# A change to a kernel

A Trainium2 kernel in Tile for eight cores. Each change is traced through the code before it is run; then its result is given, and at the end why.

## The inputs

From the reference program:

~~~python
D_MODEL = 1024
BATCH = 1
SEQ = 2048
DEPTH = 1
CHUNK = 64
QBLOCK = 128
HEAD_DIM = 64
MIX_WIDTH = D_MODEL
A_HEADS = 4
A_WIDTH = A_HEADS * 2 * HEAD_DIM
B_HEADS = 8
B_WIDTH = B_HEADS * HEAD_DIM
IN_WIDTH = 6 * 512
D_FF = ((8 * D_MODEL // 3 + 255) // 256) * 256
PLE_DIM = 256
ROPE_THETA = 10000.0
LN_EPS = 1e-5
DEEPNORM_ALPHA = (2.0 * DEPTH) ** 0.25
DEEPNORM_BETA = (8.0 * DEPTH) ** -0.25
kernel_name = "hymba_diff_stickbreak_deepnorm_encoder"
_first_inputs = setup_float32
_narrow_inputs = setup_float32
~~~

The reference program's inputs, by name, type and shape, before any split over the cores:

~~~text
x: bfloat16 [1, 2048, 1024]
p: bfloat16 [1, 1, 2048, 256]
ln_emb_g: bfloat16 [1024]
ln_emb_b: bfloat16 [1024]
w_in: bfloat16 [1, 1024, 3072]
lam_q1: bfloat16 [1, 64]
lam_k1: bfloat16 [1, 64]
lam_q2: bfloat16 [1, 64]
lam_k2: bfloat16 [1, 64]
subln_g: bfloat16 [1, 128]
w_out: bfloat16 [1, 1024, 1024]
ln1_g: bfloat16 [1, 1024]
ln1_b: bfloat16 [1, 1024]
w_ffn_gate: bfloat16 [1, 1024, 2816]
w_ffn_up: bfloat16 [1, 1024, 2816]
w_ffn_down: bfloat16 [1, 2816, 1024]
ln2_g: bfloat16 [1, 1024]
ln2_b: bfloat16 [1, 1024]
w_ple_gate: bfloat16 [1, 1024, 1024]
b_ple_gate: bfloat16 [1, 1024]
w_ple_proj: bfloat16 [1, 256, 1024]
ln3_g: bfloat16 [1, 1024]
ln3_b: bfloat16 [1, 1024]
~~~

## The kernel

This version passes the check below.

~~~python
import numpy as np
import ml_dtypes
from concourse import mybir
import concourse.bass as bass
from concourse.libnrt import PhysicalAddress, get_dma_mask_from_physical, logical_to_physical_core_id
BF = mybir.dt.bfloat16
F16 = mybir.dt.float16
F32 = mybir.dt.float32
ACT = mybir.ActivationFunctionType
ALU = mybir.AluOpType
AX = mybir.AxisListType
ENG = mybir.EngineType
ALPHA = 2.0 ** 0.25
EPS = 1e-5
GROUPS = [list(range(8))]
NEG = -1e30
def input_shard_spec():
    return {}
def _consts():
    P = 128
    ident = np.eye(P)
    rot = np.zeros((P, P))
    for d in range(32):
        rot[64 + d + 32, 64 + d] = -1.0
        rot[64 + d, 64 + d + 32] = 1.0
    kk, qq = np.meshgrid(np.arange(P), np.arange(P), indexing="ij")
    late = np.where(kk >= qq, NEG, 0.0)
    mq = np.zeros((P, P))
    mq[64, 0:64] = NEG
    mk = np.zeros((P, P))
    mk[64, 64:128] = 1.0
    cb = np.concatenate([ident, rot, late, mq, mk], axis=1).astype(ml_dtypes.bfloat16)
    ntri = np.where(kk >= qq, -1.0, 0.0)
    sel = np.zeros((16, 16))
    for b in range(16):
        sel[b, 0:b] = 1.0
    ch = np.concatenate([ntri, np.broadcast_to(sel.reshape(1, -1), (P, 256))], axis=1).astype(np.float16)
    ksel = np.zeros((64, 2048))
    for b in range(16):
        ksel[b, b * 128:(b + 1) * 128] = -1.0
        ksel[32 + b, b * 128:(b + 1) * 128] = -1.0
    inv = (1.0 / (np.float32(10000.0) ** (np.arange(0, 64, 2, dtype=np.float32) / np.float32(64)))).astype(np.float32)
    ang = np.arange(2048, dtype=np.float32)[:, None] * inv[None, :]
    ang = np.concatenate([ang, ang], axis=-1).T
    cs = np.stack([np.cos(ang), np.sin(ang)], axis=1)
    return cb, ch, ksel.astype(ml_dtypes.bfloat16), cs.astype(ml_dtypes.bfloat16)
def _merge(*gens):
    state = [[g, n, 0] for g, n in gens]
    while state:
        s = min(state, key=lambda s: (s[2] + 0.5) / s[1])
        try:
            next(s[0])
            s[2] += 1
        except StopIteration:
            state.remove(s)
def _run(gen):
    for _ in gen:
        pass
def kernel(tc, ins, outs):
    nc = tc.nc
    with tc.manual_schedule(engines={ENG.PE, ENG.Activation, ENG.DVE, ENG.Pool, ENG.SP}):
        _body(tc, nc, ins, outs[0])
def _body(tc, nc, ins, out):
    cb_np, ch_np, ks_np, cs_np = _consts()
    cb_d = nc.inline_tensor(cb_np, name="cst_b")
    ch_d = nc.inline_tensor(ch_np, name="cst_h")
    ks_d = nc.inline_tensor(ks_np, name="cst_ks")
    cs_d = nc.inline_tensor(cs_np, name="cst_cs")
    with (
        tc.sbuf_pool(name="cp", bufs=1) as cp,
        tc.sbuf_pool(name="sm", bufs=2) as sm,
        tc.sbuf_pool(name="wa", bufs=1, side="right") as wa,
        tc.psum_pool(name="pp", bufs=6) as pp,
        tc.psum_pool(name="pa", bufs=1) as pa,
    ):
        wb_cm = tc.sbuf_pool(name="wb", bufs=1, side="right")
        wb = wb_cm.__enter__()
        wk_cm = tc.sbuf_pool(name="wk", bufs=4, side="right")
        wk = wk_cm.__enter__()
        hp_cm = tc.sbuf_pool(name="hp", bufs=1, side="right")
        hp = hp_cm.__enter__()
        rp_cm = tc.sbuf_pool(name="rp", bufs=2, side="right")
        rp = rp_cm.__enter__()
        hq_cm = tc.sbuf_pool(name="hq", bufs=1)
        hq = hq_cm.__enter__()
        def bank():
            return pp.tile([128, 512], F32, name="s", tag="s")
        def bankb():
            return pp.tile([128, 8, 128], BF, name="sb", tag="s")
        def acc(j):
            return pa.tile([128, 512], F32, name=f"acc{j}")
        def load(t, src):
            nc.sync.dma_start(out=t, in_=src)
        def flat(name):
            return ins[name][0, :] if len(ins[name].shape) == 2 else ins[name][:]
        def bcast(t, name):
            load(t, flat(name).rearrange("(o n) -> o n", o=1).partition_broadcast(128))
            return t
        pid = nc.sync.partition_id()
        mhalf = cp.tile([128, 4], F32, name="mhalf")
        nc.gpsimd.memset(mhalf[:], -0.5)
        warm = sm.tile([128, 1], F32, name="warm", bufs=1)
        nc.scalar.activation(warm[:], mhalf[:, 0:1], ACT.Softplus)
        cb = cp.tile([128, 5, 128], BF, name="cb")
        ident, rotm, smask, mqm, mkm = (cb[:, i] for i in range(5))
        PN = (("ln_emb_g", 8), ("ln_emb_b", 8), ("ln1_g", 8), ("ln1_b", 8), ("ln2_g", 8), ("ln2_b", 8), ("subln_g", 1))
        pcb = cp.tile([128, 49], BF, name="pcb")
        pcf = cp.tile([128, 49], F32, name="pcf")
        cols = {}
        o = 0
        for n, w in PN:
            cols[n] = pcf[:, o:o + w]
            o += w
        xs = [hq.tile([128, 1024], BF, name=f"x{t}") for t in range(2)]
        for t, lo, n in ((0, 0, 512), (0, 512, 512), (1, 0, 1024)):
            if t:
                load(cb[:].rearrange("p a b -> p (a b)"), cb_d[:, :])
            load(xs[t][:, lo:lo + n], ins["x"][0, bass.ds(pid * 128 + t * 1024, 128), lo:lo + n])
        for i in range(2):
            load(pcb[:, 8 * i:8 * i + 8], flat(PN[i][0]).rearrange("(k p) -> p k", p=128))
        wi = hp.tile([128, 8, 448], BF, name="wi")
        wv = ins["w_in"][0].rearrange("(k p) n -> p k n", p=128)
        for o, s, w in ((0, pid * 64 + 1536, 64), (64, pid * 64, 64), (128, pid * 64 + 2048, 64), (192, pid * 64 + 512, 64)):
            load(wi[:, :, o:o + w], wv[:, :, bass.ds(s, w)])
        K4 = wa.tile([128, 4, 2048], BF, name="K4")
        KA, KB, QA, QB = (K4[:, i] for i in range(4))
        cs = hq.tile([128, 2, 2048], BF, name="cs")
        ch = wb.tile([128, 384], F16, name="ch")
        ntri = ch[:, 0:128]
        dum = hq.tile([128, 512], BF, name="dum")
        nc.vector.memset(dum[:], 0.0)
        def spin(n):
            ps = bank()
            for _ in range(n):
                nc.tensor.matmul(ps[:], lhsT=dum[:, 0:128], rhs=dum[:], start=True, stop=True)
        def ln_stat(y, js, st):
            for j in js:
                nc.vector.bn_stats(out=st[:, j, :], in_=y[:, j * 512:(j + 1) * 512])
        def ln_rs(st):
            mv = sm.tile([128, 2], F32, name="mv")
            nc.vector.bn_aggr(out=mv[:], in_=st.rearrange("p a b -> p (a b)"))
            rs = sm.tile([128, 1], F32, name="rs")
            nc.gpsimd.tensor_scalar(out=rs[:], in0=mv[:, 1:2], scalar1=EPS, scalar2=None, op0=ALU.add)
            nc.gpsimd.tensor_tensor(out=rs[:], in0=rs[:], in1=mhalf[:, 0:1], op=ALU.pow)
            return mv, rs
        def ln_apply(y, mv, rs, pool, name):
            xh = pool.tile([128, 1024], BF, name=name)
            for j in range(2):
                sl = slice(j * 512, (j + 1) * 512)
                nc.vector.tensor_scalar(out=xh[:, sl], in0=y[:, sl], scalar1=mv[:, 0:1], scalar2=rs[:], op0=ALU.subtract, op1=ALU.mult)
            return xh
        def new_st():
            return sm.tile([128, 2, 6], F32, name="st")
        def half_T(xh, h, dst, g, b, on_act):
            ps = bankb()
            for k in range(4):
                kt = h * 4 + k
                nc.tensor.transpose(ps[:, k], xh[:, kt * 128:(kt + 1) * 128], ident)
            for k in range(4):
                kt = h * 4 + k
                if on_act[k]:
                    nc.scalar.activation(dst[:, k, :], ps[:, k], ACT.Identity, bias=b[:, kt:kt + 1], scale=g[:, kt:kt + 1])
                else:
                    nc.vector.tensor_scalar(out=dst[:, k, :], in0=ps[:, k], scalar1=g[:, kt:kt + 1], scalar2=b[:, kt:kt + 1], op0=ALU.mult, op1=ALU.add)
        def transposed(xh, dsts, g, b):
            for h in range(2):
                half_T(xh, h, dsts[h], g, b, (h == 1,) * 4)
        PIECES = (((0, 1), (1, 1), (2, 2), (4, 2), (6, 2)), ((0, 4), (4, 4)))
        xhs, hos, has = [], [], []
        for t in range(2):
            hos.append([hq.tile([128, w, 128], BF, name=f"ho{t}{q}") for q, (_, w) in enumerate(PIECES[t])])
            has.append([hp.tile([128, 8, w, 128], BF, name=f"ha{t}{q}") for q, (_, w) in enumerate(PIECES[t])])
        def hall(t, r, kt):
            for q, (k0, w) in enumerate(PIECES[t]):
                if k0 <= kt < k0 + w:
                    return has[t][q][:, r, kt - k0, :]
        def view(a):
            return a[:].rearrange("p r k f -> p r (k f)")
        spin(8)
        def after_send(ap):
            nc.gpsimd.memset(ap, 0.0)
        sent = {}
        def embed(cc, t):
            st = new_st()
            ln_stat(xs[t], (0, 1), st)
            mv, rs = ln_rs(st[:])
            if t == 0:
                nc.vector.tensor_copy(pcf[:, 0:16], pcb[:, 0:16])
            xhs.append(ln_apply(xs[t], mv, rs, hq, f"xh{t}"))
            yield
            pst = [bankb() for j in range(2)]
            for q, (k0, w) in enumerate(PIECES[t]):
                for kt in range(k0, k0 + w):
                    nc.tensor.transpose(pst[q % 2][:, kt], xhs[t][:, kt * 128:(kt + 1) * 128], ident)
            for q, (k0, w) in enumerate(PIECES[t]):
                for kt in range(k0, k0 + w):
                    src, g, b = pst[q % 2][:, kt], cols["ln_emb_g"][:, kt:kt + 1], cols["ln_emb_b"][:, kt:kt + 1]
                    if q % 2 == 0:
                        nc.vector.tensor_scalar(out=hos[t][q][:, kt - k0, :], in0=src, scalar1=g, scalar2=b, op0=ALU.mult, op1=ALU.add)
                    else:
                        nc.scalar.activation(hos[t][q][:, kt - k0, :], src, ACT.Identity, bias=b, scale=g)
            for q in range(len(PIECES[t])):
                sem = cc.sems[len(sent)]
                inc = cc.remote_dma_broadcast_einops(view(has[t][q]), hos[t][q][:].rearrange("p k f -> p (k f)"), remote_sem=sem, repeat="R p f -> S p R f")
                sent[t, q] = (sem, inc)
            if t == 0:
                after_send(cs[64:128, 0, 0:1])
            yield
        def arrive(cc, t, q):
            sem, inc = sent[t, q]
            cc.wait_inc(sem, inc, acquire=[view(has[t][q])])
        def qk_mm(ps, c, qk, kts):
            r0 = (c % 2) * 4
            for kt in kts:
                nc.tensor.matmul(ps[:], lhsT=wi[:, kt, qk * 128:qk * 128 + 128], rhs=hall(c // 2, slice(r0, r0 + 4), kt),
                                 start=(kt == 0), stop=(kt == 7))
        pss = [acc(0), acc(1), bank(), bank()]
        def qk_first(cc, q):
            arrive(cc, 0, q)
            k0, w = PIECES[0][q]
            for n in range(4):
                qk_mm(pss[n], n // 2, n % 2, range(k0, k0 + w))
        with tc.collective(replica_groups=GROUPS, shared_outs=[view(a) for h in has for a in h], sems=7) as cc:
            e0, e1 = embed(cc, 0), embed(cc, 1)
            _run(e0)
            spin(10)
            next(e1)
            qk_first(cc, 0)
            qk_first(cc, 1)
            _run(e1)
            qk_first(cc, 2)
            qk_first(cc, 3)
            arrive(cc, 0, 4)
            for q in range(2):
                arrive(cc, 1, q)
        for j in range(2):
            load(cs[64:128, j, 0:1024], cs_d[:, j, 0:1024])
        after_send(cs[64:128, 0, 1024:1025])
        for j in range(2):
            load(cs[64:128, j, 1024:2048], cs_d[:, j, 1024:2048])
        for o, s, w in ((256, pid * 64 + 2560, 64), (320, (pid // 2) * 128 + 1024, 128)):
            load(wi[:, :, o:o + w], wv[:, :, bass.ds(s, w)])
        after_send(KB[64:128, 0:1])
        load(KB[64:128, :], ks_d[:, :])
        load(ch[:], ch_d[:, :])
        o = 0
        for n, w in PN:
            if o >= 16:
                load(pcb[:, o:o + w], flat(n).rearrange("(k p) -> p k", p=128))
            o += w
        bcs = hq.tile([128, 2, 1024], BF, name="bcs")
        bcast(bcs[:, 0], "ln_emb_g")
        bcast(bcs[:, 1], "ln_emb_b")
        bc1 = cp.tile([128, 2, 1024], BF, name="bc1")
        bcast(bc1[:, 0], "ln1_g")
        bcast(bc1[:, 1], "ln1_b")
        lams = sm.tile([128, 4, 64], BF, name="lams", bufs=1)
        for i, n in enumerate(("lam_q1", "lam_k1", "lam_q2", "lam_k2")):
            load(lams[:, i], ins[n][0:1, :].partition_broadcast(128))
        nc.gpsimd.memset(KA[0:64, :], 0.0)
        nc.gpsimd.memset(KA[0:1, :], 1.0)
        c2 = wb.tile([128, 16, 128], BF, name="c2")
        nc.gpsimd.memset(c2[:], 0.0)
        V = wb.tile([128, 16, 193], BF, name="V")
        nc.gpsimd.memset(V[:, :, 192:193], 1.0)
        def resid(r, xh, g, b):
            nc.gpsimd.tensor_tensor(out=r[:], in0=xh[:], in1=g, op=ALU.mult)
            nc.gpsimd.tensor_tensor(out=r[:], in0=r[:], in1=b, op=ALU.add)
            return r
        hres = [cp.tile([128, 1024], BF, name=f"hres{t}") for t in range(2)]
        def qk_out(ps, c, qk):
            sl = slice(c * 512, (c + 1) * 512)
            tmp = rp.tile([128, 512], BF, name="qkraw", bufs=4)
            nc.scalar.activation(tmp[:], ps[:], ACT.Copy, scale=0.125 if qk == 0 else 1.0)
            nc.gpsimd.tensor_copy((QB, KB)[qk][0:64, sl], tmp[0:64, :])
            t1 = rp.tile([128, 512], BF, name="ropet1")
            (nc.gpsimd if c > 1 else nc.vector).tensor_tensor(out=t1[64:128, :], in0=tmp[64:128, :], in1=cs[64:128, 0, sl], op=ALU.mult)
            return tmp, t1
        def qk_rope(tmp, t1, c, qk):
            sl = slice(c * 512, (c + 1) * 512)
            rp_ = bank()
            nc.tensor.matmul(rp_[:], lhsT=rotm, rhs=tmp[:], start=True, stop=True)
            t2 = rp.tile([128, 512], BF, name="ropet2")
            nc.vector.tensor_tensor(out=t2[64:128, :], in0=rp_[64:128, :], in1=cs[64:128, 1, sl], op=ALU.mult)
            nc.vector.tensor_tensor(out=(QA, KA)[qk][64:128, sl], in0=t1[64:128, :], in1=t2[64:128, :], op=ALU.add)
        def qk_second():
            late = []
            for c in (2, 3):
                for qk in range(2):
                    ps = acc(qk)
                    qk_mm(ps, c, qk, range(0, 4))
                    yield
                    qk_mm(ps, c, qk, range(4, 8))
                    late.append((*qk_out(ps, c, qk), c, qk))
                    if len(late) > 1:
                        qk_rope(*late.pop(0))
                    yield
            yield
            while late:
                qk_rope(*late.pop(0))
        def v_block(blk, j=0, on_act=True):
            t, r = blk // 8, blk % 8
            ps = acc(j)
            for kt in range(8):
                nc.tensor.matmul(ps[:, 0:192], lhsT=hall(t, r, kt), rhs=wi[:, kt, 256:448], start=(kt == 0), stop=(kt == 7))
            if on_act:
                nc.scalar.activation(V[:, blk, 0:192], ps[:, 0:192], ACT.Copy)
            else:
                nc.vector.tensor_copy(V[:, blk, 0:192], ps[:, 0:192])
        sps = [(wa if c == 3 else wb).tile([128, 4 * c + 4, 512], F16, name=f"sp{c}") for c in range(4)]
        mp = wb.tile([128, 16, 4], F32, name="mp")
        def strict(ap):
            nc.gpsimd.affine_select(out=ap, in_=ap, pattern=[[1, 128]], compare_op=ALU.is_gt, fill=0.0, base=0, channel_multiplier=-1)
        def pass1(c):
            nb = 4 * c + 4
            mx = [(4 * c + qi, pc) for qi in range(4) for pc in range(c + 1)]
            sp = sps[c]
            for b0 in range(0, nb, 2):
                post = []
                for b in (b0, b0 + 1):
                    i = b - 4 * c
                    off = max(0, i) * 128
                    z = bank()
                    nc.tensor.matmul(z[:, off:512], lhsT=KB[0:64, b * 128:(b + 1) * 128], rhs=QB[0:64, c * 512 + off:(c + 1) * 512], start=True, stop=True)
                    qb, pc = mx[b]
                    n = min(512, (qb + 1) * 128 - pc * 512)
                    s = bank()
                    diag = pc == qb // 4
                    nc.tensor.matmul(s[:, 0:n], lhsT=QA[64:128, qb * 128:(qb + 1) * 128], rhs=KA[64:128, pc * 512:pc * 512 + n], start=True, stop=not diag)
                    if diag:
                        nc.tensor.matmul(s[:, n - 128:n], lhsT=mqm[64:128, :], rhs=mkm[64:128, :], start=False, stop=True)
                    post.append((b, i, off, z, qb, pc, n, s))
                for b, i, off, z, qb, pc, n, s in post:
                    nc.scalar.activation(sp[:, b, off:512], z[:, off:512], ACT.Softplus)
                    if i >= 0:
                        strict(sp[:, b, off:off + 128])
                    nc.vector.tensor_reduce(out=mp[:, qb, pc:pc + 1], in_=s[:, 0:n], axis=AX.X, op=ALU.max)
                yield
        def carry(c):
            sp = sps[c]
            cps = acc(1)
            for qi in range(4):
                qb = 4 * c + qi
                b0 = min(1, qb)
                for b in range(b0, qb + 1):
                    nc.tensor.matmul(cps[:, qi * 16:qi * 16 + 16], lhsT=sp[:, b, qi * 128:(qi + 1) * 128],
                                     rhs=ch[:, 128 + b * 16:144 + b * 16], start=(b == b0), stop=(b == qb))
                if qi % 2:
                    yield
            m = sm.tile([128, 4], F32, name="mrow")
            cc_ = slice(4 * c, 4 * c + 4)
            nc.vector.tensor_reduce(out=m[:], in_=mp[:, cc_, 0:c + 1], axis=AX.X, op=ALU.max)
            nc.vector.tensor_scalar(out=c2[:, cc_, 0:1].rearrange("p a o -> p (a o)"), in0=m[:], scalar1=-1.0, scalar2=None, op0=ALU.mult)
            cv = cps[:, 0:64].rearrange("p (a m) -> p a m", m=16)
            nc.vector.tensor_copy(c2[:, cc_, 64:80], cv)
            nc.vector.tensor_tensor(out=c2[:, cc_, 96:112], in0=cv, in1=c2[:, cc_, 64:80], op=ALU.subtract)
            yield
            mt = bankb()
            for qi in range(4):
                nc.tensor.transpose(mt[:, qi], c2[:, 4 * c + qi], ident)
            sl = slice(c * 512, (c + 1) * 512)
            mtf = mt[:, 0:4].rearrange("p a b -> p (a b)")
            nc.vector.tensor_copy(QA[0:64, sl], mtf[0:64, :])
            if c < 3:
                nc.scalar.activation(QB[64:128, sl], mtf[64:128, :], ACT.Copy)
            else:
                nc.vector.tensor_copy(QB[64:128, sl], mtf[64:128, :])
            yield
        send = [wb.tile([128, 8, 192], BF, name=f"send{t}") for t in range(2)]
        recvb = [cp.tile([128, 8, 192], BF, name=f"recv{t}") for t in range(2)]
        pend = []
        accs = {}
        def pv():
            c, b, pT, aT = pend.pop(0)
            if b == 0:
                accs[c] = [acc(j) if c else bank() for j in range(2)]
            i = b - 4 * c
            for qi in range(max(0, i), 4):
                a = accs[c][qi // 2]
                o = (qi % 2) * 256
                last = b == 4 * c + qi
                nc.tensor.matmul(a[:, o + 64:o + 193], lhsT=pT[:, qi * 128:(qi + 1) * 128], rhs=V[:, b, 64:193],
                                 start=(b == 0 and qi % 2 == 0), stop=last, skip_group_check=True)
                nc.tensor.matmul(a[:, o:o + 64], lhsT=aT[:, qi * 128:(qi + 1) * 128], rhs=V[:, b, 0:64],
                                 start=False, stop=last, skip_group_check=True)
            for j in range(2):
                if c != 1 and b == 4 * c + 2 * j + 1:
                    norm_out(c, j)
        def norm_out(c, j):
            t, d = c // 2, (4 * c + 2 * j) % 8
            a = accs[c][j][:].rearrange("p (q f) -> p q f", q=2)
            rl = sm.tile([128, 2, 1], F32, name="rl")
            nc.vector.reciprocal(rl[:], a[:, :, 192:193])
            nc.vector.tensor_tensor(out=send[t][:, d:d + 2, 64:192], in0=a[:, :, 64:192], in1=rl[:].broadcast_to([128, 2, 128]), op=ALU.mult)
            nc.vector.tensor_copy(send[t][:, d:d + 2, 0:64], a[:, :, 0:64])
        def pass2(c):
            nb = 4 * c + 4
            sp = sps[c]
            for b in range(nb):
                i = b - 4 * c
                off = max(0, i) * 128
                on_pe = i >= 0 and c < 2
                qs = slice(c * 512 + off, (c + 1) * 512)
                ks = slice(b * 128, (b + 1) * 128)
                S = bank()
                nc.tensor.matmul(S[:, off:512], lhsT=KA[:, ks], rhs=QA[:, qs], start=True, stop=not on_pe)
                if on_pe:
                    nc.tensor.matmul(S[:, off:off + 128], lhsT=mkm, rhs=mqm, start=False, stop=True)
                Es = bank()
                nc.tensor.matmul(Es[:, off:512], lhsT=KB[:, ks], rhs=QB[:, qs], start=True, stop=False)
                nc.tensor.matmul(Es[:, off:512], lhsT=ntri, rhs=sp[:, b, off:512], start=False, stop=not on_pe)
                if on_pe:
                    nc.tensor.matmul(Es[:, off:off + 128], lhsT=ident, rhs=smask, start=False, stop=True)
                pT = wk.tile([128, 512], BF, name="pT")
                aT = wk.tile([128, 512], BF, name="aT")
                nc.scalar.activation(pT[:, off:512], S[:, off:512], ACT.Exp)
                nc.scalar.activation(aT[:, off:512], Es[:, off:512], ACT.Exp)
                if i >= 0 and not on_pe:
                    nc.gpsimd.memset(pT[64:128, off:off + 64], 0.0)
                    strict(aT[:, off:off + 128])
                pend.append((c, b, pT, aT))
                while len(pend) > (2 if c > 1 else 1):
                    pv()
                yield
        def flush(c):
            while pend and pend[0][0] == c:
                pv()
        def exchange(t):
            with tc.collective(replica_groups=GROUPS, shared_outs=[recvb[t][:]], sems=1) as cc:
                (recv,) = cc.sems
                inc = cc.remote_dma_broadcast_einops(recvb[t][:], send[t][:], remote_sem=recv, rearrange="R p S f -> S p R f")
                cc.wait_inc(recv, inc, acquire=[recvb[t][:]])
        for n in range(4):
            qk_mm(pss[n], n // 2, n % 2, (6, 7))
            pss[n] = (*qk_out(pss[n], n // 2, n % 2), n // 2, n % 2)
            if n:
                qk_rope(*pss[n - 1])
        second = qk_second()
        next(second)
        qk_rope(*pss[3])
        gu = {}
        def load_gu(g, view_):
            n = min(512, 2816 - g * 512)
            for j, w in enumerate(("w_ffn_gate", "w_ffn_up")):
                load(view_[:, j, :, 0:n], ins[w][0, :, g * 512:g * 512 + n].rearrange("(k p) n -> p k n", p=128))
            gu[g] = view_
        pools = {}
        def open_pool(name, **kw):
            pools[name] = tc.sbuf_pool(name=name, bufs=1, **kw)
            return pools[name].__enter__()
        def close_pool(name):
            pools.pop(name).__exit__(None, None, None)
        wga = []
        def p1():
            late = []
            for c in range(4):
                for k, _ in enumerate(pass1(c)):
                    yield
                    if k >= 1 and c > 1 and late:
                        try:
                            next(late[0])
                        except StopIteration:
                            late.pop(0)
                if c < 3:
                    late.append(carry(c))
                if c == 2:
                    for t in range(2):
                        resid(hres[t], xhs[t], bcs[:, 0], bcs[:, 1])
                    hq_cm.__exit__(None, None, None)
                    wga.append(open_pool("wga"))
                    for g in range(3):
                        load_gu(g, wga[0].tile([128, 2, 8, 512], BF, name=f"gu{g}"))
            yield late
        first = p1()
        def some(n):
            for _ in range(n):
                next(first)
                yield
        def vs(blks):
            for blk in blks:
                v_block(blk)
                yield
        next(second)
        _merge((second, 7), (some(6), 6))
        _merge((vs(range(0, 13)), 13), (some(14), 14))
        v_block(13)
        for g in next(first):
            _run(g)
        nc.scalar.activation(warm[:], mhalf[:, 0:1], ACT.Exp)
        g3 = carry(3)
        next(g3)
        next(g3)
        next(g3)
        v_block(14, 0, False)
        v_block(15, 1, False)
        lexp = cp.tile([128, 2], F32, name="lexp")
        for i in range(2):
            pr = sm.tile([128, 64], F32, name="lpr")
            nc.gpsimd.tensor_tensor(out=pr[:], in0=lams[:, 2 * i], in1=lams[:, 2 * i + 1], op=ALU.mult)
            nc.vector.tensor_reduce(out=lexp[:, i:i + 1], in_=pr[:], axis=AX.X, op=ALU.add)
        rp_cm.__exit__(None, None, None)
        hp_cm.__exit__(None, None, None)
        wgt = open_pool("wgb")
        tp = open_pool("tp")
        wo = wgt.tile([128, 8, 1024], BF, name="wo")
        for k in range(0, 8, 4):
            load(wo[:, k:k + 4], ins["w_out"][0, k * 128:(k + 4) * 128, :].rearrange("(k p) n -> p k n", p=128))
        load_gu(3, wgt.tile([128, 2, 8, 512], BF, name="gu3"))
        def resid_add(pss_, r, parts=((0, 512), (512, 512))):
            y = tp.tile([128, 1024], F32, name="y", bufs=2)
            st = sm.tile([128, 3, 6], F32, name="st3")
            for k, (lo, n) in enumerate(parts):
                sl = slice(lo, lo + n)
                nc.vector.scalar_tensor_tensor(out=y[:, sl], in0=r[:, sl], scalar=ALPHA, in1=pss_[k][:, 0:n], op0=ALU.mult, op1=ALU.add)
                nc.vector.bn_stats(out=st[:, k, :], in_=y[:, sl])
            return (y, *ln_rs(st[:, 0:len(parts)]))
        def combine(t):
            rv = recvb[t][:].rearrange("p (h m) f -> p h m f", m=2)
            d = tp.tile([128, 4, 128], F32, name="d")
            nc.vector.scalar_tensor_tensor(out=d[:], in0=rv[:, :, 1, 64:192], scalar=nlam[:], in1=rv[:, :, 0, 64:192], op0=ALU.mult, op1=ALU.add)
            ma = tp.tile([128, 8, 128], BF, name="ma")
            sq = tp.tile([128, 4, 128], F32, name="sq", tag="y", bufs=2)
            nc.vector.tensor_tensor(out=sq[:], in0=d[:], in1=d[:], op=ALU.mult)
            ss = sm.tile([128, 4], F32, name="ss")
            nc.vector.tensor_reduce(out=ss[:], in_=sq[:], axis=AX.X, op=ALU.add)
            nc.gpsimd.tensor_scalar(out=ss[:], in0=ss[:], scalar1=1.0 / 128, scalar2=EPS, op0=ALU.mult, op1=ALU.add)
            nc.gpsimd.tensor_tensor(out=ss[:], in0=ss[:], in1=mhalf[:], op=ALU.pow)
            nc.vector.tensor_copy(ma[:, 4:8].rearrange("p a (b c) -> p (a b) c", c=64), recvb[t][:, :, 0:64])
            nc.vector.tensor_tensor(out=ma[:, 0:4], in0=d[:], in1=ss[:].rearrange("p (a o) -> p a o", o=1).broadcast_to([128, 4, 128]), op=ALU.mult)
            return ma
        def mix_T(ma):
            mT = [tp.tile([128, 4, 128], BF, name=f"mT{h}") for h in range(2)]
            for h in (1, 0):
                ps = bankb()
                for k in range(4):
                    nc.tensor.transpose(ps[:, k], ma[:, h * 4 + k], ident)
                if h == 0:
                    nc.vector.tensor_scalar(out=mT[0][:], in0=ps[:, 0:4], scalar1=sg[:], scalar2=None, op0=ALU.mult)
                else:
                    nc.scalar.activation(mT[1][:], ps[:, 0:4], ACT.Copy)
            return mT
        def out_proj(t, mT, get=lambda j: bank()):
            ac = [get(j) for j in range(2)]
            for h in (1, 0):
                for j in range(2):
                    for k in range(4):
                        kt = h * 4 + k
                        nc.tensor.matmul(ac[j][:], lhsT=mT[h][:, k], rhs=wo[:, kt, j * 512:(j + 1) * 512], start=(kt == 4), stop=(kt == 3))
            return resid_add(ac, hres[t])
        def new_hT():
            return tp.tile([128, 8, 128], BF, name="hT", bufs=2)
        def to_hT(xh, g, b):
            hT = new_hT()
            transposed(xh, [hT[:, 0:4], hT[:, 4:8]], g, b)
            return hT
        r1 = [cp.tile([128, 1024], BF, name=f"r1{t}") for t in range(2)]
        r2 = [cp.tile([128, 1024], BF, name=f"r2{t}", tag=f"hres{t}") for t in range(2)]
        p = pass2(2)
        next(p)
        next(p)
        _run(g3)
        nlam = cp.tile([128, 1], F32, name="nlam")
        nc.scalar.activation(lexp[:], lexp[:], ACT.Exp)
        nc.vector.tensor_scalar(out=nlam[:], in0=lexp[:, 1:2], scalar1=lexp[:, 0:1], scalar2=-0.2, op0=ALU.subtract, op1=ALU.add)
        nc.vector.tensor_copy(pcf[:, 16:49], pcb[:, 16:49])
        sg = cp.tile([128, 1], F32, name="sg")
        nc.vector.tensor_scalar(out=sg[:], in0=cols["subln_g"], scalar1=0.8, scalar2=None, op0=ALU.mult)
        _run(p)
        _run(pass2(3))
        p = pass2(1)
        next(p)
        flush(3)
        exchange(1)
        pw = K4[:, 0:2, 1024:2048]
        ptok = K4[:, 2, 1024:1536].rearrange("p (t f) -> p t f", t=2)
        after_send(pw[:, 0, 0:1])
        load(pw, ins["w_ple_proj"][0].rearrange("(k p) n -> p k n", p=128))
        for t in range(2):
            load(ptok[:, t], ins["p"][0, 0, bass.ds(pid * 128 + t * 1024, 128), :])
        gu4 = wa.tile([128, 2, 8, 512], BF, name="gu4", tag="sp3")
        load_gu(4, gu4)
        _run(p)
        p = pass2(0)
        next(p)
        flush(1)
        ma1 = combine(1)
        for j in range(2):
            norm_out(1, j)
        mT1 = mix_T(ma1)
        pps = bankb()
        pT = sm.tile([128, 4, 128], BF, name="pTt", bufs=1)
        for k in range(4):
            nc.tensor.transpose(pps[:, k], ptok[:, k // 2, (k % 2) * 128:(k % 2) * 128 + 128], ident)
        nc.scalar.activation(pT[:], pps[:, 0:4], ACT.Copy)
        y1, mv1, rs1 = out_proj(1, mT1, acc)
        x1 = ln_apply(y1, mv1, rs1, sm, "xh_d")
        _run(p)
        def e_proj(t):
            eps = [bank() if t else acc(j) for j in range(2)]
            for j in range(2):
                for k in range(2):
                    nc.tensor.matmul(eps[j][:], lhsT=pT[:, t * 2 + k], rhs=pw[:, k, j * 512:(j + 1) * 512], start=(k == 0), stop=(k == 1))
            return eps
        eps0 = e_proj(0)
        nc.scalar.activation(warm[:], mhalf[:, 0:1], ACT.Silu)
        h1 = to_hT(x1, cols["ln1_g"], cols["ln1_b"])
        flush(0)
        exchange(0)
        wk_cm.__exit__(None, None, None)
        wb_cm.__exit__(None, None, None)
        dn = open_pool("dn", side="right")
        bpl = dn.tile([128, 1024], BF, name="bpl")
        one0 = dn.tile([128, 128], BF, name="one0")
        wdB = dn.tile([128, 10, 1024], BF, name="wdB")
        gu5 = dn.tile([128, 2, 8, 256], BF, name="gu5")
        pe_ = dn.tile([128, 2, 1024], BF, name="pe")
        def e_out(t, eps):
            for j in range(2):
                nc.scalar.activation(pe_[:, t, j * 512:(j + 1) * 512], eps[j][:], ACT.Copy, scale=0.5)
        e_out(0, eps0)
        e_out(1, e_proj(1))
        wdA = wa.tile([128, 8, 1024], BF, name="wdA", tag="K4")
        def wdn(f):
            return wdA[:, f] if f < 8 else wdB[:, f - 8] if f < 18 else wdC[:, f - 18]
        def gate_up(hT, gT, gs):
            for g in gs:
                nt = min(4, 22 - g * 4)
                gp, up = bank(), bank()
                for dst, j in ((gp, 0), (up, 1)):
                    for f in range(nt):
                        for kt in range(8):
                            nc.tensor.matmul(dst[:, f * 128:(f + 1) * 128], lhsT=gu[g][:, j, kt, f * 128:(f + 1) * 128], rhs=hT[:, kt],
                                             start=(kt == 0), stop=(kt == 7))
                sl = dn.tile([128, 512], BF, name="silu", bufs=2)
                nc.scalar.activation(sl[:, 0:nt * 128], gp[:, 0:nt * 128], ACT.Silu)
                nc.vector.tensor_tensor(out=gT[:, g * 4:g * 4 + nt].rearrange("p a b -> p (a b)"), in0=sl[:, 0:nt * 128], in1=up[:, 0:nt * 128], op=ALU.mult)
        def new_gT():
            return dn.tile([128, 22, 128], BF, name="gT")
        def down(gT, r, parts=((0, 512), (512, 512)), between=lambda: None):
            ac = [acc(0), acc(1), None]
            for k, (lo, n) in enumerate(parts):
                if k == 2:
                    ac[2] = bank()
                for f in range(22):
                    nc.tensor.matmul(ac[k][:, 0:n], lhsT=gT[:, f], rhs=wdn(f)[:, lo:lo + n], start=(f == 0), stop=(f == 21))
                if k == 0:
                    between()
            return resid_add(ac, r, parts)
        gT1 = new_gT()
        ma0 = combine(0)
        gate_up(h1, gT1, (0,))
        def load_dn(view_, k0, n, gate=True):
            if gate:
                nc.gpsimd.tensor_copy(view_[:, 0, 0:1], recvb[0][:, 0, 0:1])
            load(view_, ins["w_ffn_down"][0, k0 * 128:(k0 + n) * 128, :].rearrange("(k p) n -> p k n", p=128))
        for j in range(2):
            nc.gpsimd.tensor_copy(gu5[:, j, 0, 0:1], recvb[0][:, 0, 0:1])
        load_gu(5, gu5)
        for k in (0, 4):
            load_dn(wdA[:, k:k + 4], k, 4)
        for k in (0, 5):
            load_dn(wdB[:, k:k + 5], 8 + k, 5)
        resid(r1[1], x1, bc1[:, 0], bc1[:, 1])
        gate_up(h1, gT1, (1,))
        mT0 = mix_T(ma0)
        gate_up(h1, gT1, (2,))
        y0, mv0, rs0 = out_proj(0, mT0)
        wo2 = wgt.tile([128, 8192], BF, name="wo2", tag="wo")
        wdC = wo2[:, 0:4096].rearrange("p (k n) -> p k n", n=1024)
        load_dn(wdC, 18, 4, gate=False)
        bc23 = wo2[:, 4096:8192].rearrange("p (a n) -> p a n", a=4)
        for i, n in enumerate(("ln2_g", "ln2_b", "ln3_g", "ln3_b")):
            bcast(bc23[:, i], n)
        x0 = ln_apply(y0, mv0, rs0, sm, "xh_d")
        gate_up(h1, gT1, (3,))
        h0 = to_hT(x0, cols["ln1_g"], cols["ln1_b"])
        gate_up(h1, gT1, (4, 5))
        resid(r1[0], x0, bc1[:, 0], bc1[:, 1])
        nc.gpsimd.memset(bpl[:], 0.0)
        load(bpl[0:1, :], ins["b_ple_gate"][0:1, :])
        nc.gpsimd.memset(one0[:], 0.0)
        nc.gpsimd.memset(one0[0:1, :], 1.0)
        y1, mv1, rs1 = down(gT1, r1[1])
        gT0 = new_gT()
        gate_up(h0, gT0, (0,))
        x1 = ln_apply(y1, mv1, rs1, sm, "xh_d")
        gate_up(h0, gT0, (1,))
        plg = wga[0].tile([128, 8, 1024], BF, name="plg", tag="gu0")
        load(plg[:], ins["w_ple_gate"][0].rearrange("(k p) n -> p k n", p=128))
        h1 = to_hT(x1, cols["ln2_g"], cols["ln2_b"])
        nc.vector.tensor_scalar(out=bc23[:, 0], in0=bc23[:, 0], scalar1=ALPHA, scalar2=None, op0=ALU.mult)
        for t in (1, 0):
            nc.vector.scalar_tensor_tensor(out=r2[t][:], in0=bc23[:, 1], scalar=ALPHA, in1=pe_[:, t], op0=ALU.mult, op1=ALU.add)
        def ple_base(t, xh):
            xg = [tp.tile([128, 4, 128], BF, name=f"xg{j}", tag=f"mT{j}") for j in range(2)]
            xg = [x_[:].rearrange("p a b -> p (a b)") for x_ in xg]
            js = [slice(j * 512, (j + 1) * 512) for j in range(2)]
            for j in range(2):
                nc.gpsimd.tensor_tensor(out=xg[j], in0=xh[:, js[j]], in1=bc23[:, 0, js[j]], op=ALU.mult)
                yield
            for j in range(2):
                nc.vector.tensor_tensor(out=r2[t][:, js[j]], in0=xg[j], in1=r2[t][:, js[j]], op=ALU.add)
                yield
        _run(ple_base(1, x1))
        gate_up(h0, gT0, (2, 3, 4, 5))
        late = wgt.tile([128, 8, 1024], BF, name="late", tag="gu3")
        def ple_mm(hT, gps, parts, kts):
            for gp, (lo, n) in zip(gps, parts):
                for kt in kts:
                    nc.tensor.matmul(gp[:, 0:n], lhsT=hT[:, kt], rhs=plg[:, kt, lo:lo + n], start=False, stop=(kt == 7))
        def ple_bias(gps, parts):
            for gp, (lo, n) in zip(gps, parts):
                nc.tensor.matmul(gp[:, 0:n], lhsT=one0[:], rhs=bpl[:, lo:lo + n], start=True, stop=False)
        def ple_tanh(gp, n):
            th = dn.tile([128, 512], BF, name="th", bufs=3)
            nc.scalar.activation(th[:, 0:n], gp[:, 0:n], ACT.Tanh, scale=0.5)
            return th
        def ple_y(t, y, th, lo, n, eng=nc.vector):
            js = slice(lo, lo + n)
            eng.tensor_tensor(out=th[:, 0:n], in0=th[:, 0:n], in1=pe_[:, t, js], op=ALU.mult)
            eng.tensor_tensor(out=y[:, js], in0=th[:, 0:n], in1=r2[t][:, js], op=ALU.add)
        def ple_st(y, st, k, lo, n):
            nc.vector.bn_stats(out=st[:, k, :], in_=y[:, lo:lo + n])
        evs = [wga[0].tile([128, 2, 7, 512], BF, name=f"ev{t}", tag=f"gu{1 + t}") for t in range(2)]
        def to_first(cc, items):
            for arm in tc.SwitchCoreId([ENG.Pool, ENG.SP]):
                rank = arm.logical % 8
                base = arm.logical - rank
                phys = [logical_to_physical_core_id(base + r, arm.node_id_4, trn_type="TRN2") for r in range(8)]
                masks = [get_dma_mask_from_physical(p_, phys[0]) for p_ in phys]
                pa_ = PhysicalAddress.from_phys(phys[0], node_id=arm.node_id_4)
                for sem, dst, src, store in items:
                    if rank:
                        cc.remote_dma(dst[:, rank - 1], src, remote_sem=sem, pid=pa_.pnc, routing_id=pa_.rid, dma_engine_mask=masks[rank])
                    else:
                        cc.wait_entry_barrier(synchronizes=[dst])
                        load(store[:, 0], src)
                        cc.wait_inc(sem, sum(bin(m_).count("1") for m_ in masks[1:]), acquire=[dst])
                        load(store[:, 1:8], dst)
        def finish(cc, t, y, mv, rs, other):
            o = late[:, 2 + t]
            ev = evs[t]
            items = []
            nc.vector.scalar_tensor_tensor(out=y[:, 0:512], in0=y[:, 0:512], scalar=mv[:, 0:1], in1=bc23[:, 2, 0:512], op0=ALU.subtract, op1=ALU.mult)
            next(other, None)
            nmr = sm.tile([128, 1], F32, name="nmr")
            nc.vector.scalar_tensor_tensor(out=nmr[:], in0=mv[:, 0:1], scalar=-1.0, in1=rs[:], op0=ALU.mult, op1=ALU.mult)
            for j in range(2):
                js = slice(j * 512, (j + 1) * 512)
                if j:
                    xo = sm.tile([128, 512], BF, name="xo")
                    nc.scalar.activation(xo[:], y[:, js], ACT.Identity, bias=nmr[:], scale=rs[:])
                    nc.vector.tensor_tensor(out=xo[:], in0=xo[:], in1=bc23[:, 2, js], op=ALU.mult)
                    nc.vector.tensor_tensor(out=o[:, js], in0=xo[:], in1=bc23[:, 3, js], op=ALU.add)
                else:
                    nc.vector.scalar_tensor_tensor(out=o[:, js], in0=y[:, js], scalar=rs[:], in1=bc23[:, 3, js], op0=ALU.mult, op1=ALU.add)
                    next(other, None)
                items.append((cc.sems[2 * t + j], ev[:, j], o[:, js],
                              out[0, t * 1024:(t + 1) * 1024, js].rearrange("(r p) d -> p r d", p=128)))
            to_first(cc, items)
            _run(other)
        def new_y(t):
            return late[:, t], sm.tile([128, 3, 6], F32, name="st3")
        parts1 = ((0, 512), (512, 512))
        gps1 = [None, None]
        th1 = []
        yl1, st1 = new_y(1)
        def ple_1(j):
            gps1[j] = bank()
            ple_bias(gps1[j:j + 1], parts1[j:j + 1])
            ple_mm(h1, gps1[j:j + 1], parts1[j:j + 1], range(8))
            th1.append(ple_tanh(gps1[j], 512))
        def ple_1a():
            ple_1(0)
            ple_y(1, yl1, th1[0], 0, 512)
            ple_st(yl1, st1, 0, 0, 512)
        y0, mv0, rs0 = down(gT0, r1[0], ((0, 512), (512, 256), (768, 256)), ple_1a)
        x0 = ln_apply(y0, mv0, rs0, sm, "xh_d")
        ple_1(1)
        h0 = new_hT()
        parts0 = ((0, 256), (256, 512), (768, 256))
        gps0 = [acc(0), acc(1), bank()]
        ple_bias(gps0, parts0)
        for h in range(2):
            half_T(x0, h, h0[:, 4 * h:4 * h + 4], cols["ln2_g"], cols["ln2_b"], (1, 1, 1, 1))
        for kt in range(4):
            ple_mm(h0, gps0, parts0, (kt,))
        for k in (1, 0, 2):
            ple_mm(h0, gps0[k:k + 1], parts0[k:k + 1], range(4, 8))
        base0 = ple_base(0, x0)
        next(base0)
        next(base0)
        with tc.collective(replica_groups=GROUPS, shared_outs=[e[:, j] for e in evs for j in range(2)], sems=4) as cc:
            ple_y(1, yl1, th1[1], 512, 512)
            ple_st(yl1, st1, 1, 512, 512)
            mvs = ln_rs(st1[:, 0:2])
            finish(cc, 1, yl1, *mvs, base0)
            yl, st = new_y(0)
            for k in (1, 0, 2):
                ple_y(0, yl, ple_tanh(gps0[k], parts0[k][1]), *parts0[k], nc.vector if k else nc.gpsimd)
                if k == 1:
                    ple_st(yl, st, 1, *parts0[1])
            for k in (0, 2):
                ple_st(yl, st, k, *parts0[k])
            finish(cc, 0, yl, *ln_rs(st[:]), iter(()))
        close_pool("dn")
        close_pool("tp")
        close_pool("wgb")
        close_pool("wga")
~~~

## The check

Each version is built for the chip and then run in the instruction-level simulator with its race detector on. The run must end, and the outputs must be finite and agree with the reference within bounds. A version can fail by a data race, a semaphore race, a deadlock, NaN or inf, wrong values, a read of memory that it has not written, or a refusal by the build. The simulator fills memory that was never written with NaN and refuses most reads of bytes that still belong to an earlier tile. Tile gives a tile its slot at its first write; tiles of one tag take their slots in the order in which the code first writes them, while other ready work may be reordered; a deadlock over slots is found when the kernel is built. The race detector takes semaphore waits and drains, with what follows from them, as order. Queue order serves between TensorE's matmuls and transposes, except in the row-tile case below; on another engine it does not order a compute instruction's write after an earlier compute instruction's read, whatever the distance. It also counts as data races, when nothing orders them, two engines on one PSUM bank and 32-partition quadrant, reads included; two matmuls from different row tiles of one tiling mode into one bank and quadrant; and two Pool instructions in which different Q7 cores both read or both write the same 16 partitions, the cores being counted from each operand's start partition. A wait on an engine's compute instruction covers its earlier compute instructions. Most reads of SBUF or PSUM bytes last written under another tensor's name are refused, padding included.

## Change 1, to the kernel above

~~~diff
--- before.py
+++ after.py
@@ -116,8 +116,9 @@
             if t:
                 load(cb[:].rearrange("p a b -> p (a b)"), cb_d[:, :])
             load(xs[t][:, lo:lo + n], ins["x"][0, bass.ds(pid * 128 + t * 1024, 128), lo:lo + n])
+        prow = hq.tile([16, 128], BF, name="prow")
         for i in range(2):
-            load(pcb[:, 8 * i:8 * i + 8], flat(PN[i][0]).rearrange("(k p) -> p k", p=128))
+            load(prow[8 * i:8 * i + 8, :], flat(PN[i][0]).rearrange("(k p) -> k p", p=128))
         wi = hp.tile([128, 8, 448], BF, name="wi")
         wv = ins["w_in"][0].rearrange("(k p) n -> p k n", p=128)
         for o, s, w in ((0, pid * 64 + 1536, 64), (64, pid * 64, 64), (128, pid * 64 + 2048, 64), (192, pid * 64 + 512, 64)):
@@ -180,12 +181,14 @@
         def after_send(ap):
             nc.gpsimd.memset(ap, 0.0)
         sent = {}
+        pps = bankb()
+        nc.tensor.transpose(pps[:, 0, 0:16], prow[:], ident[0:16, 0:16])
         def embed(cc, t):
             st = new_st()
             ln_stat(xs[t], (0, 1), st)
             mv, rs = ln_rs(st[:])
             if t == 0:
-                nc.vector.tensor_copy(pcf[:, 0:16], pcb[:, 0:16])
+                nc.vector.tensor_copy(pcf[:, 0:16], pps[:, 0, 0:16])
             xhs.append(ln_apply(xs[t], mv, rs, hq, f"xh{t}"))
             yield
             pst = [bankb() for j in range(2)]
@@ -273,7 +276,7 @@
             tmp = rp.tile([128, 512], BF, name="qkraw", bufs=4)
             nc.scalar.activation(tmp[:], ps[:], ACT.Copy, scale=0.125 if qk == 0 else 1.0)
             nc.gpsimd.tensor_copy((QB, KB)[qk][0:64, sl], tmp[0:64, :])
-            t1 = rp.tile([128, 512], BF, name="ropet1")
+            t1 = rp.tile([128, 512], BF, name="ropet1", bufs=4)
             (nc.gpsimd if c > 1 else nc.vector).tensor_tensor(out=t1[64:128, :], in0=tmp[64:128, :], in1=cs[64:128, 0, sl], op=ALU.mult)
             return tmp, t1
         def qk_rope(tmp, t1, c, qk):
@@ -365,7 +368,6 @@
                 nc.scalar.activation(QB[64:128, sl], mtf[64:128, :], ACT.Copy)
             else:
                 nc.vector.tensor_copy(QB[64:128, sl], mtf[64:128, :])
-            yield
         send = [wb.tile([128, 8, 192], BF, name=f"send{t}") for t in range(2)]
         recvb = [cp.tile([128, 8, 192], BF, name=f"recv{t}") for t in range(2)]
         pend = []
@@ -433,9 +435,11 @@
         for n in range(4):
             qk_mm(pss[n], n // 2, n % 2, (6, 7))
             pss[n] = (*qk_out(pss[n], n // 2, n % 2), n // 2, n % 2)
-            if n:
-                qk_rope(*pss[n - 1])
+            if n > 1:
+                qk_rope(*pss[n - 2])
         second = qk_second()
+        next(second)
+        qk_rope(*pss[2])
         next(second)
         qk_rope(*pss[3])
         gu = {}
@@ -456,7 +460,7 @@
             for c in range(4):
                 for k, _ in enumerate(pass1(c)):
                     yield
-                    if k >= 1 and c > 1 and late:
+                    if c > 1 and late:
                         try:
                             next(late[0])
                         except StopIteration:
@@ -480,9 +484,10 @@
             for blk in blks:
                 v_block(blk)
                 yield
-        next(second)
-        _merge((second, 7), (some(6), 6))
-        _merge((vs(range(0, 13)), 13), (some(14), 14))
+        def chain(*gens):
+            for g in gens:
+                yield from g
+        _merge((chain(second, vs(range(0, 13))), 20), (some(20), 20))
         v_block(13)
         for g in next(first):
             _run(g)
~~~

### Trace

1. Hunks in order.
 - (a) `prow` is new: hq pool, [16,128] BF, 256 B per partition. Its two DMAs replace the ones into `pcb[:, 0:16]`.
 - (b) `pps = bankb()` is a new tile of tag `s`, with one PE transpose. `pcf[:, 0:16]` is copied from it instead of `pcb`.
 - (c) `ropet1` goes from 2 to 4 slots in `rp`.
 - (d) The last `yield` of `carry` is removed.
 - (e) `qk_rope` lags two chunks instead of one, and `second` is advanced around `pss[2]` and `pss[3]`.
 - (f) The carry condition loses `k >= 1`.
 - (g) The two merges become one, `chain(second, vs(...))` against `some(20)`.

2. Shapes of (a) and (b). `flat(...).rearrange("(k p) -> k p", p=128)` is [8,128] and lands in rows 0-7, then 8-15. All 16 rows are written under the name `prow` before the transpose. Out = in.T @ identity: lhsT [16,128], `ident[0:16, 0:16]`, out [128,16], bf16 in and out. Element [p, 8i+k] is parameter i at 128k+p, exactly the old layout of `pcb`. The Trainium skill's PSUM page says a 2-byte transpose writes pairs as whole words. Sixteen elements at unit step from a bank start are eight aligned words, so each lands in place. The DVE copy reads just these 16 columns, with one PSUM input.

3. Who still reads `pcb[:, 0:16]`? The only other copy is `pcf[:, 16:49], pcb[:, 16:49]`, and its bytes come from the later loop with `if o >= 16`. Closed. `ident` comes from the `cb` DMA, which is written in the code before the transpose.

4. Is `pps` rebound before `embed` reads it? `embed` closes over the `_body` variable, and `pps = bankb()` recurs after `mix_T(ma1)`. `_run(e0)` has finished long before that, and `e1` does not touch it.

5. PSUM slots of tag `s`, six of them, in first-write order: spin(8), pps, pst 0 and 1 of e0, spin(10), pss[2], pss[3], then pst of e1. Only pss[2] and pss[3] are held long. `pps` is released by the DVE copy in e0, written before any later tile needs its slot. PE waits for the prow and cb DMAs, which depend on no PE work, so there is no cycle. Row tiles: the transpose has K=16 and spin has K=128 from row 0. `pps` is another tile, and a later writer of its bank waits for the DVE reader, which waited for the transpose. If spin's slot were reused instead, the row groups overlap, and the PSUM page says matmuls start and complete in program order. Closed.

6. Slots in (c) and (e). n=0: out0. n=1: out1. n=2: out2, rope0. n=3: out3, rope1. Then next(second) does half of (2,0), rope2, next(second) does its other half and the fifth `qk_out`, then rope3. The fifth `qkraw` and `ropet1` reuse slot 0, whose last reader, rope0, is already written. The sixth reuses slot 1 (rope1), the seventh slot 2 (rope2), the eighth slot 3 (rope3). With two `ropet1` slots, out2 would need rope0, written after it; with four this does not arise. `ropet2` is born and consumed inside one rope. `acc(0)` for (2,0) follows qk_out(0). Closed.

7. Space for (c). The first tight point is wga opening while `rp` is open.
 - cp: 32+1280+128+224+4096+4096+6144+96+4096 = 20192.
 - sm: 8928. wga: 49152. wa: 32768.
 - wb: 768+4096+6176+4096+8192+12288+256+6144 = 42016.
 - wk: 8192. hp: 7168+32768 = 39936. rp: 4096+4096+2048 = 10240.
 - Total 211424 against about 208 KiB (224 KiB less 16 KiB).

 Is something hidden in the about 1,400 bytes left? The unchanged later point, with wgb (32768) and tp (8192+2048+2048+2048+4096 = 18432) in place of hp and rp, is 161248+51200 = 212448, larger still. The kernel before the change fits that, so 211424 fits. `prow` counts only while hq (25856) is open, 188128 in all.

8. Step counts for (g). `second` has 9 yields; two are spent beforehand, so 7 remain, plus 13 from `vs` = 20. `pass1` yields 2+4+6+8 = 20. With equal weights `_merge` alternates, chain first. Chain steps: 0 half of (2,1); 1 out and rope(2,0); 2 and 3 (3,0) and rope(2,1); 4 and 5 (3,1) and rope(3,0); 6 the bare yield; 7 rope(3,1) and v_block(0); then v blocks 1 to 12.

9. Does `pass1` read a chunk before it is written? some steps 0-5 are c=0,1 and read chunks 0 and 1, roped before the merge. some step 6 is pass1(2) with b=0,1, qb=8, pc=0,1: QA and QB of chunk 2, KA of chunks 0 and 1 and KB of chunk 0. rope(2,0) and rope(2,1) were written in chain steps 1 and 3. Only rope(3,1), KA columns 1536-2047, is still missing. pc reaches 3 only in pass1(3), from some step 12; chain step 7 precedes even some step 7. Closed.

10. Closing hq. It happens after pass1(2) ends, inside some step 12. The last reader of `cs` is rope(3,1), chain step 7; `dum`, `xs` and `prow` are finished earlier. Nothing later names an hq tile.

11. Counts for (d) and (f). `carry` now has 3 yields and ends on its fourth next. During c=2, k=0..3 finish carry(0), and k=4,5 take two steps of carry(1). carry(2) is appended. During c=3, k=0,1 finish carry(1), k=2..5 finish carry(2). The 21st `next(first)` yields an empty list, so the `_run(g)` loop does nothing. carry(3) gets three nexts, then `_run(g3)` does its transposes. The final QA/QB writes are therefore all made, chunk 2 before pass2(2).

12. Does carry(0), first run in some step 7, meet unfinished data or accumulators? sp0 and its `mp` rows were written in some steps 0-1. `acc(1)` was last read by qk_out of (3,1) in chain step 5. `v_block` uses `acc(0)`, last read by qk_out of (3,0) in chain step 3. carry(1) first writes `acc(1)` after carry(0)'s reads of `cps`. Its writes go to QA[0:64] and QB[64:128], while pass1 reads QA[64:128] and QB[0:64]. Closed.

13. Pool neighbours. `t1` on Pool for c>1 writes and reads partitions 64-127, all three operands from partition 64. The `tmp` copy covers 0-63 from partition 0. No Pool pair meets on the same partitions from different cores within these tiles. A `ropet1` slot passing from DVE to Pool has its reader, the DVE add, written earlier, so the release is waited on.

14. Forecast: no fault survives. The riskiest access is pass1(2) reading K and Q while `second` is still open; the closing line is `if len(late) > 1: qk_rope(*late.pop(0))`, which leaves only rope(3,1) for chain step 7, needed no earlier than some step 12. The space margin is the second risk, bounded by the larger unchanged peak. A pass is expected.

Verdict before the run: it passes the check (chance of passing: 88 in 100).

### Result

The version passed the check.

## Why change 1 passed

A near version deadlocked:

~~~text
concourse.bass_interp.DeadlockException: Deadlock detected!
Tile ropet1_357 (needed by I-358, InstTensorTensor from kernel.py::280) is waiting for a slot of tag 'ropet1' (without tag= or offset=, a tile's tag is its name) of pool 'rp' (bufs=2); all of that tag's slots are held by ropet1_343, ropet1_350.
If the tiles on a line above must be live at the same time, raise bufs= for their tag or give some of them another tag.
Core 0, ins I-362, InstTensorTensor from kernel.py::287 deadlocked waiting for instruction I-358, InstTensorTensor from kernel.py::280 to start in instruction I-362
[cut]
~~~

From that version to this one:

~~~diff
--- before.py
+++ after.py
@@ -277,5 +277,5 @@
             nc.scalar.activation(tmp[:], ps[:], ACT.Copy, scale=0.125 if qk == 0 else 1.0)
             nc.gpsimd.tensor_copy((QB, KB)[qk][0:64, sl], tmp[0:64, :])
-            t1 = rp.tile([128, 512], BF, name="ropet1")
+            t1 = rp.tile([128, 512], BF, name="ropet1", bufs=4)
             (nc.gpsimd if c > 1 else nc.vector).tensor_tensor(out=t1[64:128, :], in0=tmp[64:128, :], in1=cs[64:128, 0, sl], op=ALU.mult)
             return tmp, t1
~~~

The place most easily broken is the tag `ropet1` in pool `rp`. The guard `if n > 1:` now lags `qk_rope` by two chunks, so the `qk_out` calls of n=0, 1 and 2 all write a `t1` before the first rope, `qk_rope(*pss[0])`, reads one. Three tiles are live at once, and `bufs=4` on `t1 = rp.tile([128, 512], BF, name="ropet1", bufs=4)` holds them.

The near version lacks only that `bufs=4`. Its message has `ropet1_357`, needed by I-358, finding both slots held by `ropet1_343` and `ropet1_350`: the third `t1`, with the first two. I-362 waits for I-358 to start. By its place in the file I-362 is the `t2` multiply, likely in the first `qk_rope`; it stands behind I-358 on VectorE, since c=1 takes `nc.vector`. That rope's add would free a slot, so the two wait for each other.

The deciding rule comes from the message and the check's text: tiles of one tag get slots in code order, and one whose slots are held waits. In the kernel before change 1 the lag was one chunk (`if n:`), so at most two were live and the pool's two slots sufficed. In the merge, `if len(late) > 1` keeps that limit.

On a chip. No chip run of this version is shown, and a pass in the simulator leaves that open.

The trace in hindsight. The forecast was right. Step 6 decided it: "With two `ropet1` slots, out2 would need rope0, written after it; with four this does not arise" is what the near version's message shows. Recounted, the peak is three live `t1` tiles, in four slots. The other counts hold: 20 chain steps against 20 `pass1` yields, four nexts to end each `carry`, 211424 bytes at the `wga` opening and 212448 at the later point, within about 212,800. The pass settles, in the simulator, the `pps` transpose, the missing `pcb[:, 0:16]`, the closing of `hq` and the pass1(2) reads in step 9. No step rested on left-out lines.

To carry over. When a consumer is moved one iteration later in a software pipeline, count for every tag that it reads how many tiles are first written before the first one is released, and compare that count with the tag's `bufs`.
